# A change to a kernel

A Trainium2 kernel in Tile. Each change is traced through the code before it is run; then its result is given, and at the end why.

## The inputs

From the reference program:

~~~python
D_MODEL = 1024
BATCH = 1
SEQ = 128
DEPTH = 2
DEC_BATCH = 1
DEC_SEQ = 256
PAST_LEN = 128
GRID_W = 64
N_MIXERS = 2
N_DELTA = (DEPTH + 1) // 2
N_ATTN = DEPTH // 2
DN_DK = 128
DN_DV = 128
DN_HEADS = D_MODEL // DN_DK
DN_CONV = 3
DN_CHUNK = 64
DN_KD = DN_HEADS * DN_DK
DN_VD = DN_HEADS * DN_DV
DN_QKV = 2 * DN_KD + DN_VD
DN_PROJ = DN_QKV + DN_VD + 4 * DN_HEADS
AT_HEAD_DIM = 64
AT_HEADS = D_MODEL // AT_HEAD_DIM
AT_KV_HEADS = AT_HEADS // 4
AT_GROUPS = AT_HEADS // AT_KV_HEADS
AT_WINDOW = 128
AT_QBLK = 128
AT_PROJ = (AT_HEADS + 2 * AT_KV_HEADS) * AT_HEAD_DIM
ROPE_BASE = 10000.0
FFN_DIM = ((8 * D_MODEL // 3 + 127) // 128) * 128
FFN_CONV = 3
EPS = 1e-6
kernel_name = "hybrid_deltanet_swa_diffusion_step"
F32 = jnp.float32
_drawn_inputs = setup_inputs
def setup_inputs(seed: int = 0) -> dict:
    key = jax.random.key(seed)
    ks = jax.random.split(key, 24)
    nrm = lambda k, s, sc: jax.random.normal(k, s, F32) * sc
    D = D_MODEL
    return {
        "x_prompt": nrm(ks[0], (BATCH, SEQ, D), 1.0),
        "x_sample": nrm(ks[1], (DEC_BATCH, DEC_SEQ, D), 1.0),
        "state_delta": nrm(ks[2], (DEC_BATCH, N_DELTA, 2, DN_HEADS, DN_DK, DN_DV), 0.2),
        "cache_k": nrm(ks[3], (DEC_BATCH, N_ATTN, PAST_LEN, AT_KV_HEADS, AT_HEAD_DIM), 1.0),
        "cache_v": nrm(ks[4], (DEC_BATCH, N_ATTN, PAST_LEN, AT_KV_HEADS, AT_HEAD_DIM), 1.0),
        "c": nrm(ks[5], (DEC_BATCH, D), 1.0),
        "c_ctx": nrm(ks[6], (D,), 1.0),
        "w_ada": nrm(ks[7], (DEPTH, D, 6 * D), 0.5 * D ** -0.5),
        "b_ada": nrm(ks[8], (DEPTH, 6 * D), 0.02),
        "norm_g": 1.0 + nrm(ks[9], (DEPTH, 4, D), 0.1),
        "dn_w_in": nrm(ks[10], (N_DELTA, D, DN_PROJ), D ** -0.5),
        "dn_conv_w": nrm(ks[11], (N_DELTA, DN_CONV, DN_QKV), DN_CONV ** -0.5),
        "dn_a_log": jnp.log(jax.random.uniform(ks[12], (N_DELTA, 2, DN_HEADS), F32, 1.0, 16.0)),
        "dn_dt_bias": jax.random.uniform(ks[13], (N_DELTA, 2, DN_HEADS), F32, -4.6, -2.3),
        "dn_onorm_g": 1.0 + nrm(ks[14], (N_DELTA, DN_DV), 0.1),
        "dn_w_out": nrm(ks[15], (N_DELTA, DN_VD, D), DN_VD ** -0.5),
        "at_w_qkv": nrm(ks[16], (N_ATTN, D, AT_PROJ), D ** -0.5),
        "at_sink": nrm(ks[17], (N_ATTN, AT_HEADS), 0.5),
        "at_w_o": nrm(ks[18], (N_ATTN, AT_HEADS * AT_HEAD_DIM, D), (AT_HEADS * AT_HEAD_DIM) ** -0.5),
        "ffn_w_up": nrm(ks[19], (DEPTH, D, 2 * FFN_DIM), D ** -0.5),
        "ffn_conv_w": nrm(ks[20], (DEPTH, FFN_CONV, 2 * FFN_DIM), FFN_CONV ** -0.5),
        "ffn_conv_b": nrm(ks[21], (DEPTH, 2 * FFN_DIM), 0.02),
        "ffn_w_down": nrm(ks[22], (DEPTH, FFN_DIM, D), FFN_DIM ** -0.5),
    }
def setup_inputs(seed=0):
    import zlib
    import numpy as np
    out = dict(_drawn_inputs(seed))
    spreads = {}
    factors = {'at_sink': 8.0, 'ffn_conv_b': 5.424}
    for name, (base, spread) in spreads.items():
        noise = np.random.default_rng([zlib.crc32(name.encode()), seed]).standard_normal(out[name].shape)
        drawn = base * np.exp(spread * noise) if base else spread * noise
        out[name] = __import__('jax').numpy.asarray(drawn.astype(out[name].dtype))
    for name, factor in factors.items():
        out[name] = (out[name] * factor).astype(out[name].dtype)
    return out
~~~

## The kernel

This version passes the check below. Parts that the changes do not touch are left out, as marked.

~~~python
import math
from collections import deque
from contextlib import ExitStack
import numpy as np
import concourse.bass as bass
import concourse.bacc as bacc
import concourse.tile as tile
from concourse import mybir
from concourse.bass_utils import run_bass_kernel_spmd
F32 = mybir.dt.float32
F32R = mybir.dt.float32r
BF16 = mybir.dt.bfloat16
AF = mybir.ActivationFunctionType
ALU = mybir.AluOpType
D = 1024
KD = 8
NTOK = 384
FF = 2816
KF = 22
H = 8
EPS = 1e-6
NEG = -1.0e30
DKS = 128.0 ** -0.5
STREAMS = ((0, 128), (128, 384))
HALF = (slice(0, 512), slice(512, 1024))
KB = 4
EARLYZ = 4
DN_TILES = ([(h, w) for h in range(KB) for w in range(3)] + [(h, 3) for h in range(EARLYZ)]
            + [(h, w) for h in range(KB, H) for w in range(3)] + [(h, 3) for h in range(EARLYZ, H)])
RB = 3
WB = 4
NB = 3
GOALS = (10, 16, 22)
FILL = ((11, 12), (16, 17, 18), (22, 23))
NVF = 2
TAIL = 3
HOP = 0.07
HOPP = 0.21
MMS = 1
DL1 = 0.25
DL2 = 1.6
DMIN = 0.06
DBW = 360.0
DQ = 0.47
SV = 0.0
ZD = 1
NE = 2
DN_OUT = ((1, 0), (1, 1), (1, 2), (0, 0), (0, 1), (0, 2), (1, 3), (0, 3))
CM = 0
CS = 2
SA = 0.0
SG = 0.08
TABLES = (AF.Silu, AF.Sigmoid, AF.Exp)
GR = 1
GROUPS = ((0, 1), (1, 2), (2, 4), (4, 6), (6, 8))
NP = 5
NFIRST = 6
WINDOW = 4096 / 1200
SAME = dict(P=0.0, A=SA, V=SV, G=SG, Q=0.0)
class Event:
    def __init__(self):
        self.time, self.waiters = None, []
class Slots:
    def __init__(self, items=()):
        self.items = deque((i, 0.0) for i in items)
        self.waiters = []
class Task:
    def __init__(self, gen, prio):
        self.gen, self.urgency, self.ready, self.last, self.req = gen, prio, 0.0, None, None
        self.done = Event()
    @property
    def prio(self):
        return self.urgency() if callable(self.urgency) else self.urgency
class Sched:
    def __init__(self):
        self.free = dict.fromkeys("PAVGQ", 0.0)
        self.pending, self.runnable = [], deque()
        self.eng, self.start, self.cost, self.acts, self.bw, self.seq = None, 0.0, 0.0, [], 0.0, 0
        self.work = {}
    def spawn(self, gen, prio):
        t = Task(gen, prio)
        self.acts.append(lambda end: self._begin(t, end))
        return t.done
    def set(self, ev):
        self.acts.append(lambda end: self._set(ev, end))
    def put(self, slots, *items):
        for i in items:
            self.acts.append(lambda end, i=i: self._put(slots, i, end))
    def use(self, letter, cost):
        assert letter == self.eng, (letter, self.eng)
        if letter == "P":
            win = int((self.start + self.cost) / WINDOW)
            self.work[win] = self.work.get(win, 0.0) + cost
            if self.work.get(win - 1, 0.0) < 0.37 * WINDOW:
                cost *= 2
        self.cost += cost
    def dma(self, nbytes):
        self.use("Q", DQ)
        beg = max(self.start + self.cost + DL1, self.bw)
        self.bw = beg + max(DMIN, nbytes / (DBW * 1e3))
        ev = Event()
        ev.time = self.bw + DL2
        return ev
    def _begin(self, t, time):
        t.ready = time
        self.runnable.append((t, None))
    def _set(self, ev, time):
        ev.time = time
        for w in ev.waiters:
            w.ready = max(w.ready, time + HOP)
            self.runnable.append((w, None))
        ev.waiters = []
    def _put(self, slots, item, time):
        slots.items.append((item, time))
        slots.waiters.sort(key=lambda w: w[0].prio)
        while slots.waiters and len(slots.items) >= slots.waiters[0][1]:
            t, n = slots.waiters.pop(0)
            self.runnable.append((t, self._take(t, slots, n)))
    def _take(self, t, slots, n):
        got = [slots.items.popleft() for _ in range(n)]
        t.ready = max([t.ready] + [x[1] + HOP for x in got])
        return [x[0] for x in got] if n > 1 else got[0][0]
    def _advance(self, t, val):
        granted = self.eng is not None
        while True:
# ... lines 126 to 152 left out
            if isinstance(req, Event):
                if req.time is None:
                    req.waiters.append(t)
                    return
                t.ready = max(t.ready, req.time + HOP)
            else:
                slots, n = req
                if len(slots.items) < n or any(w[0].prio <= t.prio for w in slots.waiters):
                    slots.waiters.append((t, n))
                    return
                val = self._take(t, slots, n)
    BIAS = dict(P=0.0, A=0.05, V=0.0, G=0.5, Q=0.0)
# ... lines 165 to 187 left out
class Engine:
    def __init__(self, sched, letter, eng):
        self.sched, self.letter, self.eng, self.table = sched, letter, eng, None
    def __getattr__(self, name):
        f = getattr(self.eng, name)
        def call(out, *a, lag=False, **k):
            n = math.prod(out.shape[1:])
            if self.letter == "A":
                columns = sum(w in k and not isinstance(k[w], float) for w in ("scale", "bias"))
                cost = n / 1200 + (0.155 if name == "copy" else 0.19) + 0.07 * columns + 0.19 * ("accum_out" in k)
                if name == "activation" and a[1] in TABLES and a[1] != self.table:
                    self.table, cost = a[1], cost + 1.28
# ... lines 200 to 208 left out
class Net:
    def __init__(self, ctx, tc, ins, outs):
# ... lines 211 to 215 left out
        self.cp = ctx.enter_context(tc.tile_pool(name="const", bufs=1))
        ps = ctx.enter_context(tc.tile_pool(name="ps", bufs=1, space=bass.MemoryType.PSUM))
        self.dp = ctx.enter_context(tc.tile_pool(name="dram", bufs=1, space=bass.MemoryType.DRAM))
        banks = [ps.tile([128, 512], F32, name=f"bank{n}") for n in range(8)]
        self.pj, self.bk = Slots(banks[:3]), Slots(banks[3:])
        self.lent, self.once = [], []
        self.firsts = deque()
        c = self.const
        self.x = c("x", [128, 3, D])
        self.hhi = c("hhi", [128, KD, NTOK], F32R)
        self.hlo = c("hlo", [128, KD, NTOK], F32R)
        self.raws = Slots([c(f"raw{n}", [128, 1024]) for n in range(RB)])
        self.ws = Slots([tuple(c(f"w{p}{n}", [128, 1024], F32R) for p in ("hi", "lo")) for n in range(WB)])
        self.loaded, self.wready = Slots(), Slots()
        self.junk = c("junk", [128, 512], BF16)
        self.stat = [[c(f"stat{b}{q}", [128, 5]) for q in range(2)] for b in range(3)]
    def const(self, name, shape, dtype=F32):
        return self.cp.tile(shape, dtype, name=name)
    def mm(self, out, lhsT, rhs, share=1, **kw):
        self.nc.tensor.matmul(out, lhsT, rhs, **kw)
        n, k, m = math.prod(rhs.shape[1:]), lhsT.shape[0], math.prod(lhsT.shape[1:])
        if rhs.dtype == F32R:
            cost = max(0.114, n / 2400 + 0.0133) if k == 128 else n / 2400 + 0.093
        elif "tile_position" in kw:
            cost = n / 2400
        elif k == 128 and m == 128:
            cost = 2 * max(0.112, 2 * n / 2400 + 0.003)
        else:
            cost = max(0.05, 4 * n / 2400 * (0.5 if k <= 64 or m <= 64 else 1.0))
        self.pe(cost / share, (-(-k // 32), -(-m // 32)))
    def pe(self, cost, mode):
        if mode != self.mode:
            cost += 0.3 if 1 in (mode[1], self.mode[1]) else 0.1
        self.mode = mode
        self.s.use("P", cost)
    def tr(self, out, src, ident):
        self.nc.tensor.transpose(out, src, ident)
        self.pe(0.11, (4, 4))
    def dma(self, out, src):
        ev = self.s.dma(4 * math.prod(out.shape))
        self.nc.sync.dma_start(out=out, in_=src)
        return ev
    def load(self, out, src):
        yield "Q"
        ev = self.dma(out, src)
        yield ev
    def power(self, out, src, half):
        self.G.tensor_tensor(out, src, half[:, :math.prod(out.shape[1:])], op=ALU.pow)
    def t_load(self):
        while self.wsrc:
            yield from self.load_tiles(1)
    def load_tiles(self, n):
        for _ in range(n):
            raw = yield self.raws, 1
            yield "Q"
            self.s.put(self.loaded, (raw, self.dma(raw, self.wsrc.pop(0))))
    def t_split(self):
        for _ in range(self.nw):
            raw, ev = yield self.loaded, 1
            w = yield self.ws, 1
            yield ev
            if self.boundary and len(self.wready.items) >= CS:
                yield self.boundary
            yield from self.split(raw, *w)
            self.back(self.raws, raw)
            self.s.put(self.wready, w)
    def back(self, slots, item):
        if not any(item is o for o in self.once):
            self.s.put(slots, item)
    def free_bank(self, bank):
        mine = [n for n, b in enumerate(self.lent) if b is bank]
        if mine:
            self.lent.pop(mine[0])
        self.s.put(self.bk if mine else self.pj, bank)
    def t_tile(self, m, done):
        w = yield self.wready, 1
        bank = yield (self.pj if m < 3 else self.bk), 1
        if m >= 3:
            self.lent.append(bank)
        hi, lo = (t.rearrange("p (k c) -> p k c", k=KD) for t in w)
        for g, (a, b) in enumerate(GROUPS):
            for k in range(a, b):
                yield self.hk[k]
                for j, (x, h) in enumerate(((hi, self.hhi), (hi, self.hlo), (lo, self.hhi))):
                    yield "P"
                    self.mm(bank[:, :NTOK], x[:, k, :], h[:, k, :], start=(k + j == 0), stop=(k + j == KD + 1))
        self.back(self.ws, w)
        done.val = bank
        self.s.set(done)
    def lend(self, *halves):
        self.once += halves
        self.s.put(self.ada, *halves)
    def split(self, src, hi, lo):
        yield "A"
        self.A.activation(hi, src, AF.Copy)
        yield "V"
        self.V.tensor_tensor(lo, src, hi.bitcast(F32), op=ALU.subtract)
    def fm(self):
        if self.firsts:
# ... lines 315 to 322 left out
        bank = yield self.pj, 1
        hi, lo = (t.rearrange("p (k c) -> p k c", k=KD) for t in w)
        n = 0
        for k in range(KD):
            for a, h in ((hi, self.hhi), (hi, self.hlo), (lo, self.hhi)):
                if n % MMS == 0:
                    yield "P"
                self.mm(bank[:, :NTOK], a[:, k, :], h[:, k, :], start=(n == 0), stop=(n == 3 * KD - 1))
                n += 1
        self.s.put(self.ws, w)
        return bank
    def fm_first(self, n, parts):
        held = []
        for p, (ready, ks, tok) in enumerate(parts):
            for e in ready:
                yield e
            for m in range(n):
# ... lines 340 to 349 left out
                if p == len(parts) - 1:
                    self.s.put(self.ws, w)
                    self.s.put(self.early, bank)
    def conv(self, out, bank, w, bias):
        yield "A"
        if bias is None:
            self.A.activation(out, bank[:, :NTOK], AF.Copy, scale=w[:, 1:2])
        else:
            self.A.activation(out, bank[:, :NTOK], AF.Identity, bias=bias, scale=w[:, 1:2])
        yield "V"
        for a, b in STREAMS:
            self.V.scalar_tensor_tensor(out[:, a + 1:b], bank[:, a:b - 1], w[:, 0:1], out[:, a + 1:b], op0=ALU.mult, op1=ALU.add)
        for a, b in STREAMS:
            self.V.scalar_tensor_tensor(out[:, a:b - 1], bank[:, a + 1:b], w[:, 2:3], out[:, a:b - 1], op0=ALU.mult, op1=ALU.add)
        self.free_bank(bank)
# ... lines 365 to 400 left out
        yield "Q"
        self.dma(self.cw_ff, i["ffn_conv"])
        self.s.spawn(self.t_ada(), 9)
    def t_silu(self, csil, ev):
        yield ev
        yield "A"
        self.A.activation(self.sc[:, :, 0:2].rearrange("p k s -> p s k"), csil, AF.Silu)
        self.s.set(self.csilu)
    def split_prio(self):
        return 6 if len(self.wready.items) > 1 else 2
    def load_x(self):
        self.xev = [self.dma(self.x[:, 0, :], self.i["x_prompt"])]
        self.xev += [self.dma(self.x[:, b, :], self.i["x_sample"][128 * (b - 1):128 * b]) for b in (1, 2)]
    def t_ada(self):
        for l, n, half in self.msrc:
            raw = yield self.ada, 1
            yield "Q"
            self.s.put(self.adaful, (raw, self.dma(raw, self.i["w_ada"][l, n, half])))
    def mod_prio(self):
        return 0 if not self.started else 9 if self.mod_count < self.mod_goal or self.filling else 20
    def t_mod(self):
        self.mdram = [self.dp.tile([4, 2, 6 * D], F32, name=f"mdram{l}") for l in range(2)]
        self.adram = [[self.dp.tile([2, D], F32, name=f"adram{l}{q}") for q in range(2)] for l in range(2)]
        self.gdram = [[self.dp.tile([2, D], F32, name=f"gdram{l}{q}") for q in range(2)] for l in range(2)]
        self.abs = [self.const(f"ab{n}", [32, 128]) for n in range(2)]
# ... lines 426 to 430 left out
        for l in range(2):
            wrote = []
            for n in range(4 if l == 0 else 0, 12):
# ... lines 434 to 442 left out
                for half, (raw, _) in enumerate(raws):
                    if fill or half == 0:
                        yield "P"
                    for j in range(4):
                        self.mm(bank[32 * j:32 * j + 32, :], self.sc[:, 4 * half + j, :], raw[:, j, :],
                                start=(half == 0), stop=(half == 1), tile_position=(0, 32 * j))
                    self.back(self.ada, raw)
                self.filling = False
                if fill and self.mod_count == FILL[fill[0]][-1]:
# ... lines 452 to 457 left out
                for s in range(2):
                    e = self.dma(self.mdram[l][:, s, n * 512:(n + 1) * 512], m[s::32, :])
                wrote.append(e)
                self.s.spawn(self.t_back(e, self.modev, m), 9)
                q = n // 2
# ... lines 463 to 466 left out
    def t_back(self, ev, slots, item):
        yield ev
        self.s.put(slots, item)
# ... lines 470 to 527 left out
    def t_mod_ab(self, l, w, wrote):
        t = yield self.mrows, 1
        r = yield from self.mod_rows(l, 3 * w, 2, 2 * w, t, wrote)
        ab = self.abs[w]
        self.V.scalar_tensor_tensor(ab, r, self.zero1, t["g"], op0=ALU.add, op1=ALU.mult)
        yield "Q"
        ev = self.dma(self.adram[l][w].rearrange("s (f d) -> (s f) d", f=8), ab[16:32])
        yield ev
        self.s.put(self.mrows, t)
        self.AB[l, w].val = ab
        self.s.set(self.AB[l, w])
    def t_mod_gate(self, l, w, wrote):
        t = yield self.mrows, 1
        r = yield from self.mod_rows(l, 3 * w + 2, 1, 2 * w + 1, t, wrote)
        self.V.tensor_tensor(r, r, t["g"][:16], op=ALU.mult)
        yield "Q"
        ev = self.dma(self.gdram[l][w].rearrange("s (f d) -> (s f) d", f=8), r)
        yield ev
        self.s.put(self.mrows, t)
        self.s.set(self.gates[l, w])
    def t_rows(self, ready, src, rows, ev):
        yield ready
        yield from self.load(rows, src.rearrange("s d -> (s d)").partition_broadcast(128))
        self.s.set(ev)
    def t_shift(self, ready, tiles, ev):
        hi, lo, one = tiles
        yield "G"
        for t in (hi, lo):
            self.G.memset(t.bitcast(F32), 0.0)
        yield "A"
        self.A.activation(one, self.ident[:, :16], AF.Copy)
        yield ready
        yield from self.split(ready.val[:16, :], hi[:16, :], lo[:16, :])
        self.s.set(ev)
    def rstd(self, t, evs=(None, None)):
        if evs[0]:
            yield evs[0]
        yield "V"
        self.V.tensor_scalar(t[:, 4:5], t[:, 0:1], 1.0 / D, EPS, op0=ALU.mult, op1=ALU.add)
        if evs[1]:
            yield evs[1]
        yield "V"
        self.V.scalar_tensor_tensor(t[:, 2:3], t[:, 1:2], 1.0 / D, t[:, 4:5], op0=ALU.mult, op1=ALU.add)
        yield "G"
        self.power(t[:, 3:4], t[:, 2:3], self.mhalf)
    def square(self, src, acc):
        self.A.activation(self.junk[:, :math.prod(src.shape[1:])], src, AF.Square, accum_out=acc)
    def t_square(self, src, acc):
        yield "A"
        self.square(src, acc)
    def t_acc(self, b, hf, bank, c):
        sq = self.s.spawn(self.t_square(bank, self.stat[b][0][:, hf:hf + 1]), 1 + 0.1 * b)
        self.s.spawn(self.t_gated(b, hf, bank, c, sq), 1 + 0.1 * b)
        c["sq"][b][hf] = sq
    def t_gated(self, b, hf, bank, c, sq):
        y = yield self.t512, 1
        c["y"][b][hf].val = y
        yield c["gate"][1]
        yield "V"
        self.V.tensor_tensor(y, bank, c["gate"][0][:, 0 if b == 0 else 1, HALF[hf]], op=ALU.mult)
        self.s.set(c["y"][b][hf])
        yield sq
        self.s.put(self.bk if hf == 0 else self.pj, bank)
# ... lines 591 to 623 left out
    def t_scale(self, b, hf, c):
        yield c["arow"][1]
        e = yield "VG"
        getattr(self, e).tensor_tensor(c["y"][b][hf].val, self.x[:, b, HALF[hf]], c["arow"][0][:, 0 if b == 0 else 1, HALF[hf]], op=ALU.mult)
        self.s.set(c["xa"][b][hf])
# ... lines 629 to 646 left out
        hi, lo = self.hhi[:, 4 * g:4 * g + 4, tok], self.hlo[:, 4 * g:4 * g + 4, tok]
# ... lines 648 to 650 left out
        self.V.tensor_tensor(lo, pv, hi.bitcast(F32), op=ALU.subtract)
# ... lines 652 to 693 left out
    def t_hi(self, k):
        yield "A"
        for s, (a, b) in enumerate(STREAMS):
            self.A.activation(self.hhi[:, k, a:b], self.xT[:, k, a:b], AF.Identity, bias=self.ab0[:, 0, s, k:k + 1], scale=self.ab0[:, 1, s, k:k + 1])
    def hslices(self):
        return [(self.hhi[:, k, :], self.hlo[:, k, :]) for k in range(KD)]
# ... lines 700 to 714 left out
    def tm(self, act, ready, plan, l, w, tail, nxt, hook=None):
# ... lines 716 to 721 left out
        left = {hf: sum(h == hf for t in plan for _, h in t) for hf in range(2)}
        grid = lambda n: [[Event() for _ in range(n)] for _ in range(3)]
        ctx = dict(nxt=nxt, rg=grid(2), sq=grid(2), y=grid(2), sq2=grid(2), xa=grid(2), diag=[Event() for _ in range(3)], ready=[Event() for _ in range(3)])
        total = dict(left)
        acc = {}
        def piece(b, k, hf, wt, j, first, last):
            hi, lo = wt
            ah, al = full[k].val
            t, c = slice(b * 128, (b + 1) * 128), HALF[j]
            o = acc[hf][b]
            self.mm(o, ah[:, t], hi[:, c], start=first, stop=False)
            self.mm(o, ah[:, t], lo[:, c], start=False, stop=False)
            self.mm(o, al[:, t], hi[:, c], start=False, stop=last)
        held = []
        for n, pieces in enumerate(plan):
            if n == (len(plan) - tail if hook else 0):
                pool = hook() if hook else self.pool
                if hook:
                    pool = yield from pool
                ctx["gate"] = pool.tile([128, 2, D], F32, name="gate"), Event()
                self.s.spawn(self.t_rows(self.gates[l, w], self.gdram[l][w], *ctx["gate"]), 3)
                if nxt is not None:
                    ctx["arow"] = pool.tile([128, 2, D], F32, name="arow"), Event()
                    ctx["diags"] = [pool.tile([128, 128], F32, name=f"diag{b}") for b in range(3)]
                    ctx["shift"] = [pool.tile([128, n], F32R, name=f"shift{n}{m}") for m, n in enumerate((128, 128, 16))], Event()
                    self.s.spawn(self.t_shift(self.AB[nxt], *ctx["shift"]), 3)
                    self.s.spawn(self.t_rows(self.AB[nxt], self.adram[nxt[0]][nxt[1]], *ctx["arow"]), 3)
            wt = yield self.wready, 1
            for k, _ in pieces:
                yield full[k]
            if n >= len(plan) - tail:
                held.append((wt, pieces))
                continue
            for j, (k, hf) in enumerate(pieces):
                if hf not in acc:
                    acc[hf] = yield (self.bk if hf == 0 else self.pj), 3
                for b in range(3):
                    yield "P"
                    piece(b, k, hf, wt, j, left[hf] == total[hf], left[hf] == 1)
                left[hf] -= 1
                uses[k] -= 1
                if not uses[k] and k < self.recycle:
                    self.s.put(self.ahs, full[k].val)
            self.s.put(self.ws, wt)
        base = dict(left)
        if nxt is not None:
            self.boundary = Event()
        for hf in range(2):
            if not left[hf]:
                for b in range(3):
                    self.t_acc(b, hf, acc[hf][b], ctx)
        evs = []
        for b in range(3):
            for hf in range(2):
                for wt, pieces in held:
                    for j, (k, h) in enumerate(pieces):
                        if h == hf:
                            yield "P"
                            piece(b, k, hf, wt, j, False, left[hf] == 1)
                            left[hf] -= 1
                    if b == 2 and hf == max(h for _, h in pieces):
                        self.s.put(self.ws, wt)
                if base[hf]:
                    left[hf] = base[hf]
                    self.t_acc(b, hf, acc[hf][b], ctx)
            evs.append(self.s.spawn(self.t_block(b, ctx), 1 + b * 0.1))
        if nxt is not None:
            self.nearly = NE
            self.s.spawn(self.fm_first(NE, [([r[g] for r in ctx["rg"]], range(4 * g, 4 * g + 4), slice(0, NTOK)) for g in range(2)]), 10)
            self.s.set(self.fill[2 * l + w])
            evs.append(self.filled[2 * l + w])
        for e in evs:
            yield e
        if nxt is not None:
            self.s.set(self.boundary)
            self.boundary = None
    def ffn(self, l, nxt):
        tc = self.tc
        with tc.tile_pool(name=f"ffn{l}", bufs=1) as pool:
            self.pool = pool
            g = pool.tile([128, KF, NTOK], F32, name="g")
            u = pool.tile([128, 4, 512], F32, name="u")
            us = [Slots([u[:, 2 * h + n, :NTOK] for n in range(2)]) for h in range(2)]
            self.t512 = Slots([pool.tile([128, 512], F32, name=f"y{n}") for n in range(6)])
            self.ahs = Slots([tuple(pool.tile([128, NTOK], F32R, name=f"a{p}{n}") for p in "hl") for n in range(2)])
            self.recycle = KF - 1
            ready = [[Event()] for _ in range(KF)]
            for t in range(KF):
                if l == 0 and t == 10:
                    self.mod_goal = GOALS[1]
                first = Event()
                for h in range(2):
                    bank = yield from self.fm()
                    self.s.spawn(self.t_up(l, t, h, bank, us, g, first, ready[t][0]), 4)
            self.s.put(self.ahs, *self.hslices())
            if l == 0:
                self.lend(*[pool.tile([128, 4, 512], F32, name=f"adb{n}") for n in range(2)])
                self.s.spawn(self.t_lend([e for r in ready for e in r], u), 20)
                self.spare[5] = g.rearrange("p k t -> p (k t)")[:, :2048].rearrange("p (j c) -> p j c", j=4)
            yield from self.tm(g, ready, [[(k, 0), (k, 1)] for k in range(KF)], l, 1, TAIL, nxt)
    def t_lend(self, evs, *halves):
        for e in evs:
            yield e
        self.lend(*halves)
# ... lines 826 to 841 left out
    def t_gates(self, bank, pool):
# ... lines 843 to 856 left out
        self.beta = pool.tile([128, 3, 16], F32, name="beta")
        x, y, z, z2, q, g, x0 = (pool.tile([128, 3, 16], F32, name=f"g{n}") for n in range(7))
# ... lines 859 to 889 left out
        self.gd = self.dp.tile([8, 2, NTOK], F32, name="gcdram")
        evs = [self.s.spawn(self.t_grow(gv, grow, d), 1) for d in range(2)]
        self.gc, tot, self.egc, self.negc, self.ekl, self.etot = (
            pool.tile([128, 3, 16], F32, name=f"gc{n}") for n in range(6))
# ... lines 894 to 911 left out
    def t_grow(self, gv, grow, d):
        bank = yield self.bk, 1
        pr = bank[:8, :NTOK].rearrange("p (b t) -> p b t", b=3)
        yield "P"
        for b in range(3):
            self.mm(pr[:, b, :], gv[:, b, d, :], self.tri[:, d, :], start=True, stop=True)
        yield "V"
        self.V.tensor_copy(grow[:, d, :], bank[:8, :NTOK])
        self.s.put(self.bk, bank)
    def dn_diag_view(self, flat, d):
        v = flat.rearrange("(q r) -> q r", r=2064)[24 * d:24 * d + 24, :2048]
        return v.rearrange("q (j i) -> q j i", i=128)[:, :, 0:16]
    def scratch(self, at, a, b):
        return self.x.rearrange("p b d -> p (b d)")[:, at:at + a * b].rearrange("p (a b) -> p a b", a=a)
    def workspace(self, n):
        w = self.scratch(1056 * n, 12, 32)
        return dict(w=w, Z=w[:, 0:6], W=w[:, 6:12], V1=self.scratch(1056 * n + 384, 6, 32), V2=self.scratch(1056 * n + 576, 3, 32),
                    T=self.scratch(1056 * n + 672, 3, 64), V3=self.scratch(1056 * n + 864, 3, 64))
    def delta(self, pool, nxt):
        tc, i, s = self.tc, self.i, self.s
        with ExitStack() as late:
            mp = late.enter_context(tc.tile_pool(name="dnh", bufs=1))
            mems = [mp.tile([128, 2048], F32, name=f"head{n}") for n in range(KB)]
            inner = ExitStack()
            hp = inner.enter_context(tc.tile_pool(name="dn2", bufs=1))
            t = lambda n, shape, dt=F32: hp.tile(shape, dt, name=n)
            self.maskt, self.mask16 = t("maskt", [128, 2, 128]), t("mask16", [128, 6, 32])
            self.og = t("og", [128, 1])
            self.vfs = Slots([t(f"vf{n}", [128, NTOK]) for n in range(NVF)])
            self.dms = Slots([t(f"dm{n}", [128, 2, NTOK]) for n in range(2)])
            heads = [dict(mem=m, S=m[:, :512].rearrange("p (d e t) -> p d e t", d=2, e=2), kq=m[:, 512:1280].rearrange("p (w t) -> p w t", w=2),
                          kt=m[:, 1280:1664].rearrange("p (b t) -> p b t", b=3), vs=m[:, 1664:].rearrange("p (b t) -> p b t", b=3),
                          ss=t(f"ss{n}", [128, 2, 3]), se=t(f"se{n}", [128, 2, 3]),
                          rc=t(f"rc{n}", [128, 2, 3]), sk=t(f"sk{n}", [128, 3]), rq=t(f"rq{n}", [128, 3]),
                          cc=t(f"cc{n}", [128, 3, 2, 3])) for n, m in enumerate(mems)]
            self.hslots = Slots(heads)
            nqs = [dict(N=t(f"N{n}", [128, 6, 128]), Q=t(f"Q{n}", [128, 6, 128]), Y=t(f"Y{n}", [128, 6, 128]),
                        zeroed=Event(), nd=self.dp.tile([99072], F32, name=f"nd{n}"), zd=self.dp.tile([24576], F32, name=f"zd{n}"))
                   for n in range(NB)]
            self.nqs = Slots(nqs)
            self.sol = Slots([{n: t(n, [48, 16, 16]) for n in ("X", "inv", "tmp")}])
            works = [self.workspace(n) for n in range(2)]
            self.works = Slots(works)
            self.mains = Slots([dict(X=self.scratch(2304, 6, 128).rearrange("p (s d) t -> p s d t", s=3), Xc=t("Xc", [128, 2, 2, 128]),
                                     R=t("R", [128, 2, 128]), sn=t("sn", [128, 2, 128]))])
            self.norms = Slots([dict(osb=t(f"osb{n}", [128, 3, 128]), **{k: t(f"{k}{n}", [128, 3]) for k in ("so", "rt", "rs")})
                                for n in range(2)])
            self.odone = odone = [[Event()] for _ in range(H)]
            self.gateh, self.written = set(), set()
            s.spawn(self.t_zero(nqs, works), 8)
            hs, chains = {}, []
            for h, which in DN_TILES:
                if which == 3 and h >= EARLYZ:
                    self.mod_goal = GOALS[0]
                if which == 0:
                    hs[h] = yield self.hslots, 1
                    hs[h]["ev"] = [Event() for _ in range(3)]
                    s.spawn(self.t_state(h, hs[h]), 5)
                bank = yield from self.fm()
                if which == 3:
                    s.spawn(self.t_z(h, bank, odone[h][0]), 4)
                else:
                    s.spawn(self.t_in(h, which, bank, hs[h]), 4)
                    if which == 2:
                        chains.append(s.spawn(self.t_chain(h, hs[h]), 1 + 0.1 * h))
            def hook():
                for e in chains + [o[0] for o in odone]:
                    yield e
                inner.close()
                pp = late.enter_context(tc.tile_pool(name="dn3", bufs=1))
                self.t512 = Slots([pp.tile([128, 512], F32, name=f"y{n}") for n in range(6)])
                yield "Q"
                self.load_x()
                return pp
            self.ahs, self.recycle = Slots(self.hslices()), 0
            plan = [[(2 * j, hf), (2 * j + 1, hf)] for hf, j in DN_OUT]
            yield from self.tm(self.oact, odone, plan, 0, 0, min(TAIL, 3), nxt, hook)
    def t_zero(self, nqs, works):
        i = self.i
        yield "Q"
        self.dma(self.og, i["dn_onorm_g"])
        self.dma(self.maskt, i["k_maskt"])
        self.dma(self.mask16, i["k_mask16"])
        for nq in nqs:
            yield "G"
            self.G.memset(nq["Y"], 0.0)
            yield "Q"
            ev = self.dma(nq["zd"].rearrange("(p r) -> p r", p=128), nq["Y"].rearrange("p a b -> p (a b)")[:, :192])
            yield ev
            self.s.set(nq["zeroed"])
        yield "G"
        for w in works:
            self.G.memset(w["T"][0:32, :, 32:64], 0.0)
            self.G.memset(w["T"][96:128, :, 0:32], 0.0)
    def t_state(self, h, t):
        yield "Q"
        self.dma(t["S"][:, 0, 0, :], self.i["state_delta"][0, h])
        t["sev"] = self.dma(t["S"][:, 1, 1, :], self.i["state_delta"][1, h])
# ... lines 1010 to 1022 left out
    def t_in(self, h, which, bank, t):
        if which == 2:
            t["vf"] = yield self.vfs, 1
        u = t["vf"] if which == 2 else t["kq"][:, which, :]
        yield from self.conv(u, bank, self.cw_dn[:, 3 * h + which, :], None)
        yield "A"
        self.A.activation(u, u, AF.Silu)
        self.s.set(t["ev"][which])
    def t_lengths(self, t, which):
# ... lines 1032 to 1041 left out
        for b in range(3):
            self.square(p[:, b, :], t["ss"][:, which, b:b + 1])
        self.s.put(self.bk, bank)
    def t_values(self, t):
# ... lines 1046 to 1057 left out
    def t_decay(self, h, t):
        yield self.gated
        dm = t["dm"] = yield self.dms, 1
        yield from self.load(dm, self.gd[h].rearrange("d t -> (d t)").partition_broadcast(128))
        for d in range(2):
            yield "V"
            for b in range(3):
                e = dm[:, d, b * 128:(b + 1) * 128]
                self.V.scalar_tensor_tensor(e, e, self.gc[:, b, 8 * d + h:8 * d + h + 1], self.maskt[:, d, :],
                                            op0=ALU.subtract, op1=ALU.min)
        yield "A"
        self.A.activation(dm, dm, AF.Exp)
    def t_chain(self, h, t):
# ... lines 1071 to 1076 left out
        S, kt, vs, cc, rc = t["S"], t["kt"], t["vs"], t["cc"], t["rc"]
# ... lines 1078 to 1085 left out
        V.tensor_scalar(t["se"], t["ss"], EPS, None, op0=ALU.add)
# ... lines 1087 to 1096 left out
        N, Q, Y = nq["N"], nq["Q"], nq["Y"]
# ... lines 1098 to 1117 left out
        def ks(step):
            bank = yield self.bk, 1
            p = b2(bank)
            yield "P"
            for d in range(2):
                b = blk[step][d]
                self.mm(p[:, d, :], kq[:, b, 0, :], S[:, b - 1, d, :], start=True, stop=True)
            yield "V"
            for d in range(2):
                b = blk[step][d]
                V.scalar_tensor_tensor(R[:, d, :], p[:, d, :], col(self.negc, d, b), vs[:, b, :], op0=ALU.mult, op1=ALU.add)
            s.put(self.bk, bank)
# ... lines 1130 to 1186 left out
        yield "V"
        V.tensor_tensor(o["so"], o["so"], rc[:, 1, :], op=ALU.mult)
        V.tensor_scalar(o["rt"], o["so"], 1.0 / 128 / 128, EPS, op0=ALU.mult, op1=ALU.add)
        yield "G"
        self.power(o["rs"], o["rt"], self.mhalf)
        yield "V"
        V.scalar_tensor_tensor(o["rs"], o["rs"], DKS, t["rq"], op0=ALU.mult, op1=ALU.mult)
        for b in range(3):
            V.tensor_scalar(osb[:, b, :], osb[:, b, :], o["rs"][:, b:b + 1], None, op0=ALU.mult)
# ... lines 1196 to 1202 left out
                yield "V"
            V.scalar_tensor_tensor(self.oact[:, h, :], bank[:, :NTOK], self.og, self.oact[:, h, :], op0=ALU.mult, op1=ALU.mult)
            s.set(self.odone[h][0])
        else:
            self.written.add(h)
            if e == "A":
                A.activation(self.oact[:, h, :], bank[:, :NTOK], AF.Copy, scale=self.og)
            else:
                V.tensor_scalar(self.oact[:, h, :], bank[:, :NTOK], self.og, None, op0=ALU.mult)
        s.put(self.bk, bank)
        s.put(self.norms, o)
        yield xc0
        if h < H - KB:
            s.put(self.hslots, t)
        else:
            self.lend(t["mem"].rearrange("p (j c) -> p j c", j=4))
    def t_main_back(self, ev, m):
        yield ev
        self.s.put(self.mains, m)
    def t_copy(self, out, src, bank):
        yield "V"
        self.V.tensor_copy(out, src)
    def t_context(self, h, t, Xc, px, sn, held, copied):
        yield "A"
        for d in range(2):
            self.A.activation(Xc[:, 0, d, :], px[:, 0, d, :], AF.Copy, scale=t["cc"][:, 2, d, 0:1])
        yield copied
        self.s.put(self.bk, held)
# ... lines 1231 to 1240 left out
    def t_inverse(self, h, N, Y, nq):
        s, G, V, A = self.s, self.G, self.V, self.A
        nd, zd = nq["nd"], nq["zd"]
        full = lambda a: a.rearrange("(p r) -> p r", p=6)[:, :16384].rearrange("p (j i) -> j p i", i=128)
        yield from self.load(full(nd), N)
        w = yield self.sol, 1
# ... lines 1247 to 1273 left out
        yield from self.load(Z, zd.rearrange("(p r c) -> r p c", r=128, c=32))
        flat = lambda a: a.rearrange("p a b -> p (a b)")
        q4 = [slice(32 * m, 32 * m + 32) for m in range(4)]
        Ts = lambda d, r, p: (Z[r, p, :] if d == 0 else W[r, 3 + p, :])
# ... lines 1278 to 1314 left out
        pt, py = (bank[:, :96].rearrange("p (a b) -> p a b", a=3) for bank in banks)
# ... lines 1316 to 1340 left out
        py = bank[:, :192].rearrange("p (a b) -> p a b", a=3)
# ... lines 1342 to 1350 left out
    def t_place(self, w, Y):
        for m in range(4):
            r = slice(32 * m, 32 * m + 32)
            yield "AG"
            self.copy(w["T"][r, :, 32 * (m % 2):32 * (m % 2) + 32], w["Z"][r, 0:3] if m < 2 else w["W"][r, 3:6])
        for m in range(4):
            r = slice(32 * m, 32 * m + 32)
            yield "AG"
            self.copy(Y[r, :, r], w["w"][r, 3:9])
    def t_off(self, jobs, Y, yd, py, bank):
        for d, a, b in jobs:
            yield "AV"
            self.copy(Y[a, yd(d), b], py[a])
        self.s.put(self.bk, bank)
    def attention(self, nxt):
        tc, i, s = self.tc, self.i, self.s
        with tc.tile_pool(name="at", bufs=1) as pool:
            self.pool = pool
            t = lambda n, shape, dt=F32: pool.tile(shape, dt, name=n)
            self.oact = t("o", [128, KD, NTOK])
            self.amask, self.rope = t("amask", [128, 2, 384]), t("rope", [128, 2, 256])
            self.kT, self.kcT, self.kn = t("kT", [128, 2, NTOK]), t("kcT", [128, 2, 128]), t("kn", [128, 256])
            self.vt = t("vt", [128, 4, 256])
            kc, self.sink = t("kc", [128, 256]), t("sink", [128, 8, 2])
            self.xss = Slots([t(f"xs{n}", [128, NTOK]) for n in range(2)])
            self.sws = Slots([(t(f"sw{n}", [128, 256]), t(f"rc{n}", [128, 256])) for n in range(2)])
            qs = t("q", [128, 4, 512])
            self.qs = Slots([qs[:, n, :NTOK] for n in range(4)])
            ps = t("P", [128, NP * 768])
            self.Ps = Slots([dict(P=ps[:, 768 * n:768 * (n + 1)].rearrange("p (h k) -> p h k", h=2),
                                  **{k: t(f"{k}{n}", [128, 2]) for k in ("m2", "nm", "l2", "es")}) for n in range(NP)])
            self.PTs = Slots([t(f"PT{n}", [128, 384]) for n in range(4)])
            self.t512 = Slots([t(f"y{n}", [128, 512]) for n in range(6)])
            yield "Q"
            e1 = self.dma(kc, i["cache_k"])
            self.dma(self.rope, i["k_rope"])
            self.dma(self.amask, i["k_amask"])
            self.dma(self.vt[:, 3, :], i["cache_v"])
            self.inev = self.dma(self.sink, i["at_sink"].partition_broadcast(128))
            kev, done = [Event() for _ in range(3)] + [self.inev], []
            for u in range(2):
                bank = yield from self.fm()
                kev.append(s.spawn(self.t_key(u, bank), 2))
            kev.append(s.spawn(self.t_cache(kc, e1), 3))
            yield from self.query(0, kev, done)
            ws = []
            for _ in range(2):
                w = yield self.wready, 1
                ws.append(w)
            for b in range(3):
                bank = yield self.bk, 1
                tok = slice(b * 128, (b + 1) * 128)
                for k in range(KD):
                    hi, lo = ws[k // 4]
                    wh, wl = hi[:, (k % 4) * 256:(k % 4 + 1) * 256], lo[:, (k % 4) * 256:(k % 4 + 1) * 256]
                    if k % 2 == 0:
                        yield "P"
                    self.mm(bank[:, :256], self.hhi[:, k, tok], wh, start=(k == 0), stop=False)
                    self.mm(bank[:, :256], self.hhi[:, k, tok], wl, start=False, stop=False)
                    self.mm(bank[:, :256], self.hlo[:, k, tok], wh, start=False, stop=(k == KD - 1))
                if b == 2:
                    for w in ws:
                        self.s.put(self.ws, w)
                s.spawn(self.t_value(b, bank, kev[b]), 3)
            for ti in range(1, 8):
                if ti == 3:
                    self.mod_goal = GOALS[2]
                yield from self.query(ti, kev, done)
            self.ahs, self.recycle = Slots(self.hslices()), 0
            self.s.spawn(self.t_lend([e for d in done for e in d], qs, ps[:, :2048].rearrange("p (j c) -> p j c", j=4)), 20)
            yield from self.tm(self.oact, done, [[(k, 0), (k, 1)] for k in range(KD)], 1, 0, TAIL, nxt)
    def query(self, ti, kev, done):
        bank = yield from self.fm()
        done.append([Event() for _ in range(3)])
        self.s.spawn(self.t_query(ti, bank, kev, done[ti]), 2.5)
    def t_cache(self, kc, ev):
        yield ev
        bank = yield self.bk, 1
        yield "P"
        for u in range(2):
            self.tr(bank[:, 128 * u:128 * u + 128], kc[:, 128 * u:128 * u + 128], self.ident)
        yield "V"
        self.V.tensor_copy(self.kcT, bank[:, :256].rearrange("p (u t) -> p u t", u=2))
        self.s.put(self.bk, bank)
# ... lines 1435 to 1463 left out
    def t_value(self, b, bank, done):
        yield "A"
        self.A.copy(self.vt[:, b, :], bank[:, :256])
        self.s.put(self.bk, bank)
        self.s.set(done)
        if b == 0:
            yield "Q"
            self.dma(self.o["cache_v_new"], self.vt[:, 0, :])
# ... lines 1472 to 1485 left out
    def t_unit(self, ti, b, q, done):
# ... lines 1487 to 1518 left out
        PT = []
        for hh in range(2):
            p = yield self.PTs, 1
            PT.append(p)
            bank = yield self.bk, 1
            yield "P"
# ... lines 1525 to 1545 left out
        s.set(done)
    def copy(self, out, src):
        if self.s.eng == "A":
            self.A.copy(out, src)
        else:
            {"V": self.V, "G": self.G}[self.s.eng].tensor_copy(out, src)
    def run(self):
        i = self.i
        pair = lambda a: [a[:, :1024], a[:, 1024:]]
        two = lambda a: [t for c in range(a.shape[0]) for t in pair(a[c])]
        q = two(i["at_w_q"])
        self.wsrc = [i["dn_w_ab"]] + two(i["dn_w_in"]) + two(i["dn_w_out"]) + two(i["ffn_w_up"][0]) + two(i["ffn_w_down"][0])
        self.wsrc += pair(i["at_w_k"]) + q[:1] + pair(i["at_w_v"]) + q[1:] + two(i["at_w_o"])
        self.wsrc += two(i["ffn_w_up"][1]) + two(i["ffn_w_down"][1])
        self.nw = len(self.wsrc)
        self.msrc = [(l, n, half) for l in range(2) for n in range(12) for half in range(2) if l or n > 3]
        self.s.spawn(self.main(), 10)
        with self.tc.manual_schedule():
            self.s.run()
        assert self.finished
    def main(self):
        c = self.const
        self.AB = {(l, w): Event() for l in range(2) for w in range(2) if l or w}
        self.gates = {(l, w): Event() for l in range(2) for w in range(2)}
        self.csilu, self.loadedx, self.early = Event(), Event(), Slots()
# ... lines 1571 to 1574 left out
        self.nearly = 0
        self.mod_count = self.mod_goal = 0
        self.filling = False
        self.fill, self.filled = [Event() for _ in FILL], [Event() for _ in FILL]
        self.ab0 = c("ab00", [128, 2, 2, 8])
        self.ada0 = [c(f"ada{n}", [128, 4, 512]) for n in range(2)]
        self.ada = Slots()
        self.modev = Slots([c(f"modev{n}", [128, 512]) for n in range(2)])
        self.mrows = Slots([dict(m=c("mrow", [32, 4, 128]), b=c("brow", [32, 128]), g=c("grow", [32, 128]), r=c("mrow2", [32, 128]))])
        with self.tc.tile_pool(name="dn1", bufs=1) as dn1:
            yield from self.begin(dn1)
            yield from self.delta(dn1, (0, 1))
        yield from self.ffn(0, (1, 0))
        yield from self.attention((1, 1))
        yield from self.ffn(1, None)
        self.finished = True
    def begin(self, dn1):
        self.oact = dn1.tile([128, KD, NTOK], F32, name="o")
        self.tri, self.ones = dn1.tile([128, 2, 128], F32, name="tri"), dn1.tile([128, 128], F32, name="ones")
        self.decays, self.gated, self.trio, self.abread = (Event() for _ in range(4))
        with self.tc.tile_pool(name="start", bufs=1) as pool:
            t = lambda n, shape, dt=F32: pool.tile(shape, dt, name=n)
            self.slabs = Slots([t(f"first{n}", [128, 4, 512]) for n in range(3)] + self.ada0)
            self.t512 = Slots([t(f"y{n}", [128, 512]) for n in range(6)])
            self.xT, self.junk2 = t("xT", [128, KD, NTOK]), t("junk2", [128, 512])
            once = [t(f"rawf{n}", [128, 1024]) for n in range(3)], [tuple(t(f"wf{p}{n}", [128, 1024], F32R) for p in "hl") for n in range(2)]
            self.once = once[0] + once[1]
            self.raws.items.extend((o, 0.0) for o in once[0])
            self.ws.items.extend((o, 0.0) for o in once[1])
            self.s.spawn(self.t_start(), 0)
            self.s.spawn(self.t_mod(), self.mod_prio)
            yield self.loadedx
            done = [self.s.spawn(self.t_first(b), 1) for b in range(3)]
            for k in range(KD):
                self.s.spawn(self.t_hk(k, done), 1 + 0.1 * k)
            for m in range(NFIRST):
                self.firsts.append(Event())
                self.s.spawn(self.t_tile(m, self.firsts[m]), 10 + 0.1 * m)
            ends = list(self.firsts)
            for e in self.hk:
                yield e
            self.started = True
            bank = yield from self.fm()
            self.s.spawn(self.t_gates(bank, dn1), 1)
            for e in ends + [self.abread]:
                yield e
# ... lines 1621 to 1647 left out
def _fm(w):
    n = w.shape[1] // 128
    return w.reshape(8, 128, n, 128).transpose(2, 1, 0, 3)
def _pair(t):
    n = t.shape[0]
    return t.reshape(n // 2, 2, 128, 1024).transpose(0, 2, 1, 3).reshape(n // 2, 128, 2048)
def _tm(w):
    return w.reshape(-1, 2, 128, 1024).transpose(0, 2, 1, 3).reshape(-1, 128, 2048)
# ... lines 1656 to 1706 left out
OUTS = {"y_prompt": (128, 1024), "y_sample": (256, 1024), "state_delta_new": (2, 8, 128, 128),
        "cache_k_new": (128, 256), "cache_v_new": (128, 256)}
SHAPES = {"y_prompt": (1, 128, 1024), "y_sample": (1, 256, 1024), "state_delta_new": (1, 1, 2, 8, 128, 128),
          "cache_k_new": (1, 1, 128, 4, 64), "cache_v_new": (1, 1, 128, 4, 64)}
def kernel(**inputs):
    arrays = layouts({n: np.asarray(v) for n, v in inputs.items()})
    nc = bacc.Bacc("TRN2", target_bir_lowering=False, num_devices=1)
    ins = {n: nc.dram_tensor("in_" + n, list(v.shape), F32, kind="ExternalInput").ap() for n, v in arrays.items()}
    outs = {n: nc.dram_tensor("out_" + n, list(s), F32, kind="ExternalOutput").ap() for n, s in OUTS.items()}
    with tile.TileContext(nc) as tc, ExitStack() as ctx:
        Net(ctx, tc, ins, outs).run()
    r = run_bass_kernel_spmd(nc, [{"in_" + n: v for n, v in arrays.items()}], core_ids=[0])
    return tuple(np.asarray(r.results[0]["out_" + n]).reshape(SHAPES[n]) for n in OUTS)
~~~

## The check

Each version is built for the chip and then run in the instruction-level simulator with its race detector on. The run must end, and the outputs must be finite and agree with the reference within bounds. A version can fail by a data race, a semaphore race, a deadlock, NaN or inf, wrong values, a read of memory that it has not written, or a refusal by the build. The simulator fills memory that was never written with NaN and refuses most reads of bytes that still belong to an earlier tile. Tile gives a tile its slot at its first write; tiles of one tag take their slots in the order in which the code first writes them, while other ready work may be reordered; a deadlock over slots is found when the kernel is built.

## Change 1, to the kernel above

~~~diff
--- before.py
+++ after.py
@@ -23,8 +23,8 @@
 DKS = 128.0 ** -0.5
 STREAMS = ((0, 128), (128, 384))
 HALF = (slice(0, 512), slice(512, 1024))
-KB = 4
-EARLYZ = 4
+KB = 5
+EARLYZ = 3
 DN_TILES = ([(h, w) for h in range(KB) for w in range(3)] + [(h, 3) for h in range(EARLYZ)]
             + [(h, w) for h in range(KB, H) for w in range(3)] + [(h, 3) for h in range(EARLYZ, H)])
 RB = 3
@@ -225,10 +225,12 @@
         self.hhi = c("hhi", [128, KD, NTOK], F32R)
         self.hlo = c("hlo", [128, KD, NTOK], F32R)
         self.raws = Slots([c(f"raw{n}", [128, 1024]) for n in range(RB)])
-        self.ws = Slots([tuple(c(f"w{p}{n}", [128, 1024], F32R) for p in ("hi", "lo")) for n in range(WB)])
+        self.ws = Slots([self.pair(self.cp, n) for n in range(WB - 1)])
         self.loaded, self.wready = Slots(), Slots()
         self.junk = c("junk", [128, 512], BF16)
         self.stat = [[c(f"stat{b}{q}", [128, 5]) for q in range(2)] for b in range(3)]
+    def pair(self, pool, n):
+        return tuple(pool.tile([128, 1024], F32R, name=f"w{p}{n}") for p in ("hi", "lo"))
     def const(self, name, shape, dtype=F32):
         return self.cp.tile(shape, dtype, name=name)
     def mm(self, out, lhsT, rhs, share=1, **kw):
@@ -270,9 +272,9 @@
             yield "Q"
             self.s.put(self.loaded, (raw, self.dma(raw, self.wsrc.pop(0))))
     def t_split(self):
-        for _ in range(self.nw):
+        for n in range(self.nw):
             raw, ev = yield self.loaded, 1
-            w = yield self.ws, 1
+            w = yield (self.wlast if n == self.ndelta else self.ws), 1
             yield ev
             if self.boundary and len(self.wready.items) >= CS:
                 yield self.boundary
@@ -410,7 +412,7 @@
         return 6 if len(self.wready.items) > 1 else 2
     def load_x(self):
         self.xev = [self.dma(self.x[:, 0, :], self.i["x_prompt"])]
-        self.xev += [self.dma(self.x[:, b, :], self.i["x_sample"][128 * (b - 1):128 * b]) for b in (1, 2)]
+        self.xev += 2 * [self.dma(self.x[:, 1:3, :], self.i["x_sample"].rearrange("(b p) d -> p b d", p=128))]
     def t_ada(self):
         for l, n, half in self.msrc:
             raw = yield self.ada, 1
@@ -780,7 +782,7 @@
                             piece(b, k, hf, wt, j, False, left[hf] == 1)
                             left[hf] -= 1
                     if b == 2 and hf == max(h for _, h in pieces):
-                        self.s.put(self.ws, wt)
+                        self.back(self.ws, wt)
                 if base[hf]:
                     left[hf] = base[hf]
                     self.t_acc(b, hf, acc[hf][b], ctx)
@@ -980,12 +982,18 @@
                 inner.close()
                 pp = late.enter_context(tc.tile_pool(name="dn3", bufs=1))
                 self.t512 = Slots([pp.tile([128, 512], F32, name=f"y{n}") for n in range(6)])
+                wlast = self.pair(pp, "d")
+                self.once.append(wlast)
+                s.put(self.wlast, wlast)
                 yield "Q"
                 self.load_x()
                 return pp
             self.ahs, self.recycle = Slots(self.hslices()), 0
             plan = [[(2 * j, hf), (2 * j + 1, hf)] for hf, j in DN_OUT]
             yield from self.tm(self.oact, odone, plan, 0, 0, min(TAIL, 3), nxt, hook)
+    def columns(self, m):
+        p3, p23 = (lambda a: m[:, a:a + 3]), (lambda a: m[:, a:a + 6].rearrange("p (d b) -> p d b", d=2))
+        return dict(ss=p23(0), se=p23(6), rc=p23(12), sk=p3(18), rq=p3(21), cc=m[:, 24:42].rearrange("p (c d b) -> p c d b", c=3, d=2))
     def t_zero(self, nqs, works):
         i = self.i
         yield "Q"
@@ -1212,7 +1220,7 @@
         s.put(self.bk, bank)
         s.put(self.norms, o)
         yield xc0
-        if h < H - KB:
+        if h < H - 4:
             s.put(self.hslots, t)
         else:
             self.lend(t["mem"].rearrange("p (j c) -> p j c", j=4))
@@ -1555,6 +1563,7 @@
         two = lambda a: [t for c in range(a.shape[0]) for t in pair(a[c])]
         q = two(i["at_w_q"])
         self.wsrc = [i["dn_w_ab"]] + two(i["dn_w_in"]) + two(i["dn_w_out"]) + two(i["ffn_w_up"][0]) + two(i["ffn_w_down"][0])
+        self.wlast, self.ndelta = Slots(), 8 * 4 + 8
         self.wsrc += pair(i["at_w_k"]) + q[:1] + pair(i["at_w_v"]) + q[1:] + two(i["at_w_o"])
         self.wsrc += two(i["ffn_w_up"][1]) + two(i["ffn_w_down"][1])
         self.nw = len(self.wsrc)
@@ -1584,9 +1593,11 @@
         with self.tc.tile_pool(name="dn1", bufs=1) as dn1:
             yield from self.begin(dn1)
             yield from self.delta(dn1, (0, 1))
-        yield from self.ffn(0, (1, 0))
-        yield from self.attention((1, 1))
-        yield from self.ffn(1, None)
+        with self.tc.tile_pool(name="wlast", bufs=1) as pool:
+            self.s.put(self.ws, self.pair(pool, "l"))
+            yield from self.ffn(0, (1, 0))
+            yield from self.attention((1, 1))
+            yield from self.ffn(1, None)
         self.finished = True
     def begin(self, dn1):
         self.oact = dn1.tile([128, KD, NTOK], F32, name="o")
~~~

### Trace

1. The hunks in order.
 - `KB = 5`, `EARLYZ = 3`: five `head{n}` tiles, and a new `DN_TILES` order.
 - `self.ws` starts with `WB - 1` = 3 pairs, built by the new `pair`.
 - `t_split` takes its pair from `self.wlast` when `n == self.ndelta`.
 - `load_x` merges two loads into one DMA to `x[:, 1:3, :]`.
 - `tm` returns held pairs through `back`.
 - `hook` adds the pair `wlast` in pool `dn3`, lists it in `once` and puts it in `self.wlast`.
 - A method `columns` is added.
 - A chain returns its head slot for `h < H - 4`.
 - `run` sets `self.wlast, self.ndelta = Slots(), 8 * 4 + 8`.
 - `main` wraps the last three phases in pool `wlast`, with a pair `"l"`.

2. Which tile is n = 40? `wsrc` begins with `dn_w_ab` (n = 0). `dn_w_in` has 32 tiles (n = 1 to 32), and `dn_w_out` must give the 8 entries that `DN_OUT` plans (n = 33 to 40). So n = 40 is the last tile of the delta output plan. `tail` is `min(TAIL, 3)` = 3, so plan entries 5, 6 and 7 are held, and n = 40 is entry 7. `wlast` is therefore a held pair, returned through `back`, where `item is o` matches the same tuple and drops it. It never re-enters `self.ws`.

3. Can `t_split` wait on `wlast` for ever? The hook runs at `n == len(plan) - tail` = 5, before `yield self.wready` for entry 5. It waits for the chains and the `odone` events, which need weight tiles up to n = 32 only. Entries 0 to 4 return their pairs with `self.s.put(self.ws, wt)`. Entries 5 and 6 take two of the three pairs, and entry 7 takes `wlast` once the hook has put it. `boundary` is set only after all eight entries have left `wready`, so n = 40 cannot be stopped by it. One ordinary pair stays free, as before (four minus three held). No cycle is found.

4. The first tiles: does a `once` pair of pool `start` reach `fm`, which uses a plain `put`? The slots are now three constant pairs, then the two `wf` pairs. Splits 0 to 2 use the constant pairs, 3 and 4 use `wf`, and 5 waits for a returned constant pair. `NFIRST = 6`, so tiles 3 and 4 belong to `t_tile`, which ends with `self.back(self.ws, w)`. The `wf` pairs go no further. Tile 5 needs only tile 0's pair, and tile 0 does not need tile 5.

5. Head slots: five initial slots go to heads 0 to 4. Head 5 waits for one returned by heads 0 to 3, as do 6 and 7. Four returns plus five slots make nine for eight takes, so one stays unused. Heads 4 to 7 each lend their `mem`, four as before. No chain both returns its slot and lends it, because each chain takes one branch. The z tiles 3 and 4 move later, and the printed `written` branch handles a chain that ends before its z tile. The unseen parts of `t_chain` and `t_z` are not guessed at.

6. The merged load: `"(b p) d -> p b d"` with p = 128 sends row 128·b + p to partition p, block b + 1, as the two old loads did. The partition is dim 0 on the SBUF side, as the Trainium skill's DMA page asks. `2 * [event]` leaves `xev` with three entries. The scratch views lie in the same tile `x`, so Tile orders the overwrite.

7. The late pools. `dn3` holds y 12 KiB, `wlast` 8 KiB, `gate` and `arow` 16 KiB, diagonals 1.5 KiB and shift about 1.1 KiB: near 38.6 KiB. The closed `dn2` held over 47 KiB. Pool `wlast` adds 8 KiB in place of the 8 KiB removed from `const`, so `ffn` and `attention` keep their totals. Its first write is a split, which precedes any matmul read.

8. Space while `dn2` is open: does the fifth head fit? `const` loses 8192 bytes and `dnh` gains 8192, which cancels exactly. But `heads` is unchanged and still makes six small tiles per mem: `ss`, `se`, `rc` (24 bytes each), `sk`, `rq` (12 each) and `cc` (72). Padded to 32 bytes these are 3·32 + 2·32 + 96 = 256 bytes. Four heads took 1024 bytes; five take 1280. `columns` would give one 42-float area per head, 168 bytes padded to 192, or 960 for five, but no line calls it.

9. The total in bytes, printed tiles only.
 - `const`: x 12288, hhi and hlo 24576, raws 12288, ws 24576, junk 1024, stat 192, ada 16384, modev 4096, mrows 3584, ab00 128, abs 1024 = 100160.
 - `dn1`: o 12288, tri and ones 1536, gate tiles 1536, gc 1152 = 16512.
 - `dnh`: 40960.
 - `dn2`: masks 1792, og 32, vf 3072, dm 6144, N/Q/Y 27648, sol 3072, Xc/R/sn 4096, osb 3072, small norms 192, heads 1280 = 50400.
 - The sum is 208032. The Trainium skill's SBUF page gives about 208 KiB usable, so about 4,800 bytes remain.

10. What must fit in those roughly 4,800 bytes? Among what left-out lines may allocate: `ident` (512 if 128 wide), `cw_dn` (24·3 floats, 288), `cw_ff` (at least 2·44·3 floats, 1056, and biases), `sc`, `csil`, `mhalf`, `zero1`, and perhaps `grow` (a `[8, 2, 384]` tile would be 3072). With `grow` in `dn1` they come to about the whole remainder. The exact total cannot be formed, but the peak phase is close to full, and the change adds 256 bytes net there.

11. Weighing. The slot exchange, the `once` handling, the merged load and the late pools close. The one open place is the `dn2` peak: 256 bytes more in a phase near the limit, while the helper that would have kept the small tiles below their old 1024 bytes is left uncalled. If the space is exceeded, the build refuses before any instruction runs. The forecast is a refusal for lack of SBUF space, held with moderate confidence because the left-out tiles decide the last few hundred bytes.

Verdict before the run: the build refuses it (chance of passing: 38 in 100).

### Result

The version passed the check. It also gave the right result on a Trainium2 chip.

## Why change 1 passed

A near version deadlocked:

~~~text
DeadlockException: Deadlock detected!
  line 1726, in kernel: with tile.TileContext(nc) as tc, ExitStack() as ctx:
~~~

From that version to this one:

~~~diff
--- before.py
+++ after.py
@@ -273,7 +273,7 @@
             self.s.put(self.loaded, (raw, self.dma(raw, self.wsrc.pop(0))))
     def t_split(self):
-        for _ in range(self.nw):
+        for n in range(self.nw):
             raw, ev = yield self.loaded, 1
-            w = yield self.ws, 1
+            w = yield (self.wlast if n == self.ndelta else self.ws), 1
             yield ev
             if self.boundary and len(self.wready.items) >= CS:
@@ -985,5 +985,5 @@
                 wlast = self.pair(pp, "d")
                 self.once.append(wlast)
-                s.put(self.ws, wlast)
+                s.put(self.wlast, wlast)
                 yield "Q"
                 self.load_x()
@@ -1564,4 +1564,5 @@
         q = two(i["at_w_q"])
         self.wsrc = [i["dn_w_ab"]] + two(i["dn_w_in"]) + two(i["dn_w_out"]) + two(i["ffn_w_up"][0]) + two(i["ffn_w_down"][0])
+        self.wlast, self.ndelta = Slots(), 8 * 4 + 8
         self.wsrc += pair(i["at_w_k"]) + q[:1] + pair(i["at_w_v"]) + q[1:] + two(i["at_w_o"])
         self.wsrc += two(i["ffn_w_up"][1]) + two(i["ffn_w_down"][1])
~~~

The easiest place to break is the pair `wlast`, a tile of pool `dn3` that closes with `delta`. It must carry only a weight tile whose reader finishes inside `delta`. `w = yield (self.wlast if n == self.ndelta else self.ws), 1` secures this. `ndelta` is 40; with `dn_w_ab` as n = 0, 32 `dn_w_in` tiles and 8 `dn_w_out` tiles, n = 40 is plan entry 7, a held one. Its `self.back(self.ws, wt)` finds the tuple in `once` and drops it.

The near version put the pair in `self.ws`, where any split may take it. The hook waits for every chain and `odone` before that put. Entries 0 to 4 have returned their pairs before the hook starts, so the three ordinary pairs can already serve n = 38, 39 and 40. The `dn3` pair then goes to n = 41, a feed-forward tile, and `fm_first` or `fm` returns it with a plain `self.s.put(self.ws, w)`, past the check of `once`. Likely a tile that takes over its space waits for the pair's release, and that release waits for later uses queued behind that tile's first write; `Deadlock detected!` names no tile.

The rule comes from the code: a pair must be used up before its pool closes, if later uses would be queued behind the first write of a tile that takes over its space. The 256 added bytes fit, as the build shows.

The trace in hindsight. Steps 10 and 11 went wrong. Step 9 recounts correctly to 208032 bytes, leaving about 4,800. Step 10 then placed `grow` in `dn1`, although no printed line gives its pool, and concluded that the hidden tiles "come to about the whole remainder". Without `grow` its own sized items, 512 + 288 + 1056 = 1856, stay below the remainder, and the rest was never sized. Step 11 turned this open question into a refusal. The printed evidence was an increase of 256 bytes, already inside the 208032, with about 4,800 left for the unseen tiles: the 8192 bytes of the fifth head are exactly offset by the pair removed from `const`. That shows neither an overflow nor a fit. The uncalled `columns` is only an unused method.

Steps 2 and 3 did reach the real risk and closed it correctly. They did not ask why a separate `wlast` queue was needed, which the plain `self.s.put(self.ws, w)` in `fm` and `fm_first` answers. Step 5 has a false detail: in `DN_TILES` the z tiles of heads 0 to 2 move from positions 12 to 14 to positions 15 to 17 and that of head 3 from 15 to 27, while that of head 4 stays at 28; its slot count is right. The remaining steps hold. The passing version has no space fault.

To carry over. When a buffer from a short-lived pool joins a shared queue, identify exactly which item takes it and check that every path returning that item drops it before the pool closes. A space total that still shows room with unseen tiles is not a finding of overflow.
